# A change to a kernel

A Trainium2 kernel in raw Bass. Each change is traced through the code before it is run; then its result is given, and at the end why.

## The inputs

From the reference program:

~~~python
D_MODEL = 1024
BATCH = 1
SEQ = 256
DEPTH = 4
GRID_W = 64
CTX_LEN = 256
N_MIXERS = 3
N_MLA_LAYERS = (DEPTH + 2) // 3
N_NA_LAYERS = (DEPTH + 1) // 3
N_SWA_LAYERS = DEPTH // 3
D_FF = -(-8 * D_MODEL // (3 * 256)) * 256
NORM_EPS = 1e-6
ROPE_THETA = 10000.0
NEG_INF = -1e30
Q_BLOCK = 128
MLA_HEADS = D_MODEL // 128
MLA_Q_LORA = D_MODEL // 4
MLA_KV_LORA = D_MODEL // 4
MLA_NOPE = 128
MLA_ROPE = 64
MLA_V = 128
NA_HEADS = D_MODEL // 64
NA_HEAD_DIM = 64
NA_WIN_ROWS = 8
NA_WIN_COLS = 16
SWA_HEADS = D_MODEL // 64
SWA_KV_HEADS = SWA_HEADS // 8
SWA_HEAD_DIM = 64
SWA_WINDOW = 128
SWA_BLOCK = 128
kernel_name = "hybrid_mla_na_swa_dit_trunk"
_drawn_inputs = setup_inputs
def setup_inputs(seed: int = 0) -> dict:
    key = jax.random.key(seed)
    keys = iter(jax.random.split(key, 32))
    D = D_MODEL
    def normal(shape, std=1.0):
        return jax.random.normal(next(keys), shape, jnp.float32) * std
    def weight(shape, fan_in, gain=1.0):
        return normal(shape, gain * fan_in ** -0.5)
    def norm_gain(shape):
        return 1.0 + normal(shape, 0.05)
    return {
        "x": normal((BATCH, SEQ, D)),
        "c": normal((BATCH, D)),
        "ctx": normal((BATCH, CTX_LEN, D)),
        "c_ctx": normal((D,)),
        "w_mod": weight((DEPTH, D, 6 * D), D, 0.5),
        "b_mod": normal((DEPTH, 6 * D), 0.02),
        "g_pre_mix": norm_gain((DEPTH, D)),
        "g_post_mix": norm_gain((DEPTH, D)),
        "g_pre_ffn": norm_gain((DEPTH, D)),
        "g_post_ffn": norm_gain((DEPTH, D)),
        "w_ffn_in": weight((DEPTH, D, 2 * D_FF), D),
        "w_ffn_out": weight((DEPTH, D_FF, D), D_FF),
        "mla_w_in": weight((N_MLA_LAYERS, D, MLA_Q_LORA + MLA_KV_LORA + MLA_ROPE), D),
        "mla_g_q": norm_gain((N_MLA_LAYERS, MLA_Q_LORA)),
        "mla_w_uq": weight((N_MLA_LAYERS, MLA_Q_LORA, MLA_HEADS * (MLA_NOPE + MLA_ROPE)), MLA_Q_LORA),
        "mla_g_kv": norm_gain((N_MLA_LAYERS, MLA_KV_LORA)),
        "mla_w_ukv": weight((N_MLA_LAYERS, MLA_KV_LORA, MLA_HEADS * (MLA_NOPE + MLA_V)), MLA_KV_LORA),
        "mla_w_o": weight((N_MLA_LAYERS, MLA_HEADS * MLA_V, D), MLA_HEADS * MLA_V),
        "na_w_qkv": weight((N_NA_LAYERS, D, 3 * NA_HEADS * NA_HEAD_DIM), D),
        "na_rpb": normal((N_NA_LAYERS, NA_HEADS, 2 * NA_WIN_ROWS - 1, 2 * NA_WIN_COLS - 1), 0.1),
        "na_w_o": weight((N_NA_LAYERS, NA_HEADS * NA_HEAD_DIM, D), NA_HEADS * NA_HEAD_DIM),
        "swa_w_qkv": weight((N_SWA_LAYERS, D, (SWA_HEADS + 2 * SWA_KV_HEADS) * SWA_HEAD_DIM), D),
        "swa_sink": normal((N_SWA_LAYERS, SWA_HEADS), 0.5),
        "swa_w_o": weight((N_SWA_LAYERS, SWA_HEADS * SWA_HEAD_DIM, D), SWA_HEADS * SWA_HEAD_DIM),
    }
def setup_inputs(seed=0):
    import zlib
    import numpy as np
    out = dict(_drawn_inputs(seed))
    spreads = {}
    factors = {'mla_g_q': 6.902, 'na_rpb': 8.0, 'swa_sink': 24.796}
    for name, (base, spread) in spreads.items():
        noise = np.random.default_rng([zlib.crc32(name.encode()), seed]).standard_normal(out[name].shape)
        drawn = base * np.exp(spread * noise) if base else spread * noise
        out[name] = jnp.asarray(drawn.astype(out[name].dtype))
    for name, factor in factors.items():
        out[name] = (out[name] * factor).astype(out[name].dtype)
    return out
~~~

## The kernel

This version passes the check below. Parts that the changes do not touch are left out, as marked.

~~~python
import concourse.bass as bass
from concourse import mybir
from contextlib import ExitStack
F32 = mybir.dt.float32
F32R = mybir.dt.float32r
ALU = mybir.AluOpType
ACT = mybir.ActivationFunctionType
AX = mybir.AxisListType
D_MODEL, SEQ, CTX, DEPTH = 1024, 256, 256, 4
TOK = SEQ + CTX
DT = D_MODEL // 128
D_FF = -(-8 * D_MODEL // (3 * 256)) * 256
FT = D_FF // 128
GRID_W, EPS = 64, 1e-6
ROPE_THETA = 10000.0
NEG = -1e30
LORA, NOPE, ROPE = D_MODEL // 4, 128, 64
MLA_HEADS, HEADS, HD, KV_HEADS = D_MODEL // 128, D_MODEL // 64, 64, D_MODEL // 64 // 8
WIN_ROWS, WIN_COLS = 8, 16
GRID_ROWS = SEQ // GRID_W
# ... lines 21 to 28 stand in the diff
MODS = 6 * D_MODEL // 2048
C_ID, C_ROT, C_COS, C_SIN, C_NAM, C_SWAM = 0, 128, 256, 512, 768, 832
C_ONE, C_PD, C_PL, C_EXP, C_FLIP, C_END = 1088, 1216, 1217, 1218, 1226, 1354
class Signal:
    def __init__(self, sem, known):
        self.sem, self.known, self.count = sem, known, 0
    def mark(self, label, by=1):
        self.count += by
        self.known[label] = self.count
        return self.sem, by
    def at(self, label):
        return self.sem, self.value(label)
    def value(self, label):
        return self.known.get(label, 1)
    def paced(self, i, label, step):
        first, later = self.value(label), self.value(label[:-1] + (label[-1] + step,))
        return self.sem, i * (later - first) + first
    def repeated(self, start, turns, step):
        body = self.count - start
        for label, count in list(self.known.items()):
            if start < count <= self.count:
                for i in range(1, turns):
                    self.known[label[:-1] + (label[-1] + i * step,)] = count + i * body
        self.count = start + turns * body
def weight_chunks(w):
# ... lines 54 to 56 left out
    for l in range(DEPTH):
# ... lines 58 to 81 left out
        else:
# ... lines 83 to 85 left out
            for g in range(KV_HEADS):
                kg = cols(w_qkv, (HEADS + g) * HD, HD)
# ... lines 88 to 101 left out
def trunk(nc, a, out, known):
    ctx = ExitStack()
    with ctx:
        def sb(name, shape, dt=F32):
            return ctx.enter_context(nc.sbuf_tensor(name, shape, dt))
        def sig(name):
            return Signal(ctx.enter_context(nc.semaphore(name)), known.setdefault(name, {}))
# ... lines 109 to 114 stand in the diff
        cst = sb("cst", [128, C_END])
        gT, bT, sT = sb("gT", [128, 128]), sb("bT", [128, DEPTH * 48]), sb("sT", [128, 24])
        cpad = sb("cpad", [128, DT, 32])
        modT = sb("modT", [128, 6, DT, 2])
        coefA = sb("coefA", [128, 2, DT, 2])
        coefG = sb("coefG", [128, 2, DT, 2])
# ... lines 121 to 127 stand in the diff
        sink = sb("sink", [128, HEADS])
        base = nc.sbuf_base + (-nc.sbuf_base) % 32
        fence = sb("fence", [128, (FT * TOK * 2 * 4 + 64) // 4])
        def at(name, shape, kib, dt=F32):
            return nc.alloc_sbuf_tensor_at(name, shape, dt, offset=base + kib * 1024)
        aH, aL = at("aH", [128, FT, TOK], 0, F32R), at("aL", [128, FT, TOK], 44, F32R)
        q, k = at("q", [128, DT, TOK], 0), at("k", [128, DT, TOK], 16)
        v = at("v", [128, 4, D_MODEL], 32)
        P = at("P", [128, 3, 2, TOK], 48)
        PT = at("PT", [128, 2, 6, 256], 60)
        BM = at("BM", [128, 2, 2, 256], 72)
        kd = at("kd", [128, 2, TOK], 76)
        latH, latL = at("latH", [128, 4, TOK], 48, F32R), at("latL", [128, 4, TOK], 56, F32R)
# ... lines 141 to 146 stand in the diff
        bank = [ctx.enter_context(nc.psum_tensor(f"bank{i}", [128, 512], F32)) for i in range(8)]
        STAT, RB1, RB2, AUX = bank[4], bank[5], bank[6], bank[7]
        table = nc.dram_tensor("bias_table", (HEADS, BIAS_ROWS * BIAS_COLS), F32, kind="Internal").ap()
        ident, rot = cst[:, C_ID:C_ID + 128], cst[:, C_ROT:C_ROT + 128]
# ... lines 151 to 153 left out
        per_d, per_l, expo = cst[:, C_PD:C_PD + 1], cst[:, C_PL:C_PL + 1], cst[:, C_EXP:C_EXP + 8]
# ... lines 155 to 158 left out
        table_st, stored = sig("table_st"), sig("stored")
        w_hi, w_used = [ctx.enter_context(nc.semaphore(n)) for n in ("w_hi", "w_used")]
        w_lo = [ctx.enter_context(nc.semaphore(f"w_lo{i}")) for i in range(SPLIT)]
        tile_done = sig("tile_done")
        pe_aux = sig("pe_aux")
        pe_s, pe_t, pe_o, pe_mod = sig("pe_s"), sig("pe_t"), sig("pe_o"), sig("pe_mod")
# ... lines 165 to 170 stand in the diff
        for c, (l, what, i, _) in enumerate(chunks):
            first.setdefault((l, what), c)
        load_count, per_slot = [], [0] * RAW
        for c, ch in enumerate(chunks):
# ... lines 175 to 180 left out
        def split_lo(engine, here, c, i=0, step=0):
            if c < len(chunks) and here == (c % SPLIT == SPLIT - 1):
                engine.wait_ge(w_hi, i * step + (c + 1))
                engine.tensor_tensor(wL[:, c % SPLIT, 0:size[c]], wR[:, c % RAW, 0:size[c]],
                                     wH[:, c % SPLIT, 0:size[c]].bitcast(F32), ALU.subtract)\
                    .then_inc(w_lo[c % SPLIT], 1)
# ... lines 187 to 221 left out
        prior = [max([p for p in range(g) if place[p] == place[g]], default=None) for g in range(len(tiles))]
        def psum(key):
            return bank[place[number[key]]]
        whole_with = {}
        for c, (l, what, i, _) in enumerate(chunks):
# ... lines 227 to 236 left out
        def whole(key):
            return (w_used, whole_with[key] + 1) if key in whole_with else tile_done.at(key)
        splits_at = {}
        for c, (l, what, i, _) in enumerate(chunks):
            key = ((l, what, i, 0) if what in ("uq", "ukv") else (l, what, i // 3) if what == "out" else
                   (l, what, 4 * (i // 4)) if what == "v" else (l, what, i))
            if what != "in" and c not in after_norm:
# ... lines 244 to 249 stand in the diff
            return [(0, 0, SEQ)] if l == DEPTH - 1 else [(0, 0, SEQ), (1, SEQ, TOK)]
        def units(l):
            nrt = 2 if l == DEPTH - 1 else 3
            return [(g * nrt + rt, g, rt) for g in range(DT) for rt in range(nrt)]
        def out_turns(l):
            return DT // 2 - 1 - (l == DEPTH - 1)
# ... lines 256 to 264 left out
        def _(sp):
# ... lines 266 to 278 left out
            def load_bias(l, u, g, rt):
# ... lines 280 to 283 left out
                for hh in range(2):
                    for r in range(2):
                        start = (2 * g + hh) * BIAS_ROWS * BIAS_COLS + (GRID_ROWS - 2 - 2 * rt + r) * BIAS_COLS
                        src = bass.AP(table.tensor, start, [[1, GRID_W], [BIAS_COLS, GRID_ROWS], [1, GRID_W]])
# ... lines 288 to 361 left out
        def _(act):
            def split_hi(c, i=0, step=0):
                if c >= len(chunks):
                    return
                act.wait_ge(loaded[c % RAW], i * (step // RAW * 16) + load_count[c])
                if c >= SPLIT:
                    act.wait_ge(w_used, i * step + (c - SPLIT + 1))
                act.activation(wH[:, c % SPLIT, 0:size[c]], wR[:, c % RAW, 0:size[c]], ACT.Copy).then_inc(w_hi, 1)
            def norm_squares(key, t, n):
                act.wait_ge(*x_ready(key, t))
                if t % 2 in sq_reader:
                    act.wait_ge(*sq_reader[t % 2])
                act.activation(sq[:, t % 2, 0:n], x[:, t, 0:n], ACT.Square).then_inc(*a_sq.mark((key, t)))
                sq_reader[t % 2] = pe_aux.at((key, "stat", t))
# ... lines 376 to 386 left out
            def chunk_phase(l, what, after=None):
                c = first[l, what]
                while c < len(chunks) and chunks[c][:2] == (l, what):
                    if c not in after_norm:
                        split_hi(c + AHEAD)
                    if after:
                        after(chunks[c][2])
                    c += 1
# ... lines 395 to 402 left out
            for l in range(DEPTH):
                N = width(l)
# ... lines 405 to 431 left out
                def exps(u, g, rt):
                    for hh in range(H):
# ... lines 434 to 436 left out
                        S = bank[(2 * (u % 2) + hh) if H == 2 else u % 2]
# ... lines 438 to 448 left out
                def evacuate(u, g, rt):
                    for hh in range(H):
# ... lines 451 to 453 left out
                        T = bank[4 + (hh if H == 2 else u % 2)]
                        if rt < 2:
                            dst = PT[:, hh, 0:4, rt * 128:rt * 128 + 128]
                            src = T[:, :].rearrange("p (k n) -> p k n", k=4)
                        else:
                            dst = PT[:, hh, 4:6, :].rearrange("p k (q n) -> p q k n", q=2)
                            src = T[:, :].rearrange("p (q k n) -> p q k n", q=2, k=2)
                        act.activation(dst, src, ACT.Copy).then_inc(*a_pt.mark((l, u, hh)))
                def output(g):
                    act.wait_ge(*pe_o.at((l, g)))
                    act.activation(hH[:, g, 0:N], bank[6][:, 0:N], ACT.Copy).then_inc(*a_h.mark((l, "o", g)))
# ... lines 465 to 468 left out
                    if 0 <= n - 2 < len(todo):
                        evacuate(*todo[n - 2])
                    if n >= 3 and todo[n - 3][2] == last_rt:
                        output(todo[n - 3][1])
# ... lines 473 to 491 stand in the diff
                        c = first[l, "in"] + 2 * j
                        for b in range(2):
                            if c + b not in after_norm:
                                split_hi(c + b + AHEAD, i, 2 * n)
                        act.wait_ge(w_used, i * (2 * n) + (c + 1))
                        if j >= 2:
                            act.wait_ge(*v_ffn.paced(i, (l, "hi", j - 2), n))
                        act.activation(tmp[:, j % 2, 0:N], psum((l, "in", 2 * j))[:, 0:N], ACT.Silu)\
                            .then_inc(*a_gate.mark((l, "silu", j)))
                gates(0, PEELED)
                start = a_gate.count
                with act.Fori(0, TURNS) as i:
                    gates(PEELED, PAIRS, i)
# ... lines 505 to 562 stand in the diff
                    power((l, "lat"), 8)
                    chunk_phase(l, "uq")
                    chunk_phase(l, "ukv")
                else:
                    for what in ("q", "k", "v") if KIND[l] == NA else ("q", "kd", "vs"):
                        chunk_phase(l, what)
                if heads(l) == 2:
                    todo = units(l)
                    bias_units = [w for w in todo if w[2] < 2] if KIND[l] == NA else []
                    def mask_bias(w):
                        n, (u, g, rt) = bias_units.index(w), w
                        pool.wait_ge(*biasloaded[n % 2].at((l, u, 1, 1)))
                        for hh in range(2):
                            b4 = BM[:, n % 2, hh, :].rearrange("p (i n) -> p i n", i=GRID_ROWS)
                            m4 = cst[:, C_NAM:C_NAM + 64].unsqueeze(1).broadcast_to([128, GRID_ROWS, GRID_W])
                            pool.tensor_tensor(b4, b4, m4, ALU.add).then_inc(*g_bias.mark((l, u, hh)))
                    for n, w in enumerate(todo):
# ... lines 580 to 584 left out
                        for qh in range(2 if rt == 2 else 1):
                            cut = slice(0, 512) if rt < 2 else slice(qh * 256, qh * 256 + 256)
                            pool.wait_ge(*v_soft.at((l, "recip", u, 1)))
# ... lines 588 to 650 stand in the diff
                    return gT[:, kind * 32 + l * 8:kind * 32 + l * 8 + 8].unsqueeze(2).broadcast_to([128, DT, 2])
                sc, gt = (1, 2) if which == 0 else (4, 5)
                return (sc, gain(pre)), (gt, gain(post))
            def coef_a(which, l):
                (sc, g), _ = coefficients(which, l)
                dve.scalar_tensor_tensor(coefA[:, which, :, :], modT[:, sc, :, :], 1.0, g, ALU.add, ALU.mult)\
# ... lines 657 to 664 left out
            def mod_columns(m, r):
                dve.wait_ge(*pe_aux.at((m, r, "modT")))
                src = AUX[:, :].rearrange("p (j i u) -> p i j u", j=4, i=4)[:, :, :, 0:2]
# ... lines 668 to 676 left out
            def copy_tile(dst, key, n0=0, n1=512):
                ahead(key)
                dve.wait_ge(*whole(key))
                dve.tensor_copy(dst, psum(key)[:, n0:n1]).then_inc(*v_copy.mark(key))
            def rotate(tl, key):
                dve.wait_ge(*pe_aux.at((key, "rot")))
                if rotated:
                    dve.wait_ge(*v_step.at((rotated[-1], "r3")))
                dve.tensor_tensor(tmp[:, 0, 0:256], AUX[:, 0:256], sin, ALU.mult).then_inc(*v_step.mark((key, "r1")))
                dve.tensor_tensor(tl, tl, cos, ALU.mult).then_inc(*v_step.mark((key, "r2")))
                dve.wait_ge(*v_step.at((key, "r2")))
                dve.tensor_tensor(tl, tl, tmp[:, 0, 0:256], ALU.add).then_inc(*v_step.mark((key, "r3")))
                rotated.append(key)
            rotated = []
            dve.wait_ge(*pe_aux.at("small"))
            dve.tensor_copy(gT[:, :], bank[0][:, 0:128]).then_inc(*v_copy.mark("g"))
            dve.tensor_copy(bT[:, :].rearrange("p (u n) -> p u n", u=2),
                            bank[0][:, 128:320].rearrange("p (u n) -> p u n", u=2)).then_inc(*v_copy.mark("b"))
            dve.tensor_copy(sT[:, :], bank[0][:, 320:344]).then_inc(*v_copy.mark("small"))
            for t in range(DT):
                dve.wait_ge(*pe_aux.at(("x", t)))
                dve.tensor_copy(x[:, t, :], bank[1 + t % 3][:, :]).then_inc(*v_x.mark(((0, "mix"), t)))
            mod_rows(0, 0)
            mod_columns(0, 0)
# ... lines 701 to 709 stand in the diff
                        copy_tile(lat[:, t, :], (l, "lat", t))
                    copy_tile(kpe[:, :], (l, "pe", 0))
                    dve.wait_ge(*pe_aux.at((l, "latstat", 3)))
                    dve.tensor_scalar(mean[:, :], STAT[:, 0:8], EPS, None, ALU.add).then_inc(*v_norm.mark(((l, "lat"), "mean")))
                    for t in range(4):
                        dve.wait_ge(*pe_aux.at(((l, "lat"), "bcast", t // 2)))
                        if t >= 2:
                            dve.wait_ge(*v_h.at((l, "latlo", t - 2)))
                        col = (0 if t < 2 else 4) + 2 * j + t % 2
                        dve.scalar_tensor_tensor(tmp[:, t % 2, :], lat[:, t, :], sT[:, col:col + 1],
                                                 (RB1 if t < 2 else RB2)[:, :], ALU.mult, ALU.mult)\
                            .then_inc(*v_h.mark((l, "latn", t)))
                        dve.wait_ge(*a_h.at((l, "latn", t)))
                        dve.tensor_tensor(latL[:, t, :], tmp[:, t % 2, :], latH[:, t, :].bitcast(F32), ALU.subtract)\
                            .then_inc(*v_h.mark((l, "latlo", t)))
                    rotated.clear()
                    dve.wait_ge(*v_h.at((l, "latlo", 3)))
# ... lines 727 to 741 left out
                elif KIND[l] == NA:
                    for t in range(DT):
                        src = psum((l, "q", t))
# ... lines 745 to 771 left out
                def maxima(u, g, rt):
                    for hh in range(H):
                        S = bank[(2 * (u % 2) + hh) if H == 2 else u % 2]
# ... lines 775 to 844 left out
                dve.wait_ge(*v_mod.at((l, "G", 1)))
                def outputs(what, which):
                    for t in range(DT):
# ... lines 848 to 869 stand in the diff
                def products(j0, n, i=0):
                    for j in range(j0, j0 + n):
                        c = first[l, "in"] + 2 * j
# ... lines 873 to 878 left out
                        dve.wait_ge(w_used, i * (2 * n) + (c + 2))
                        dve.wait_ge(*a_gate.paced(i, (l, "silu", j), n))
                        if j >= 2:
                            dve.wait_ge(*v_ffn.paced(i, (l, "lo", j - 2), n))
                        dve.tensor_tensor(sq[:, j % 2, 0:N], up, tmp[:, j % 2, 0:N], ALU.mult)\
                            .then_inc(*v_ffn.mark((l, "a", j)))
                        dve.tensor_tensor(inner[0], up, tmp[:, j % 2, 0:N], ALU.mult).then_inc(*v_ffn.mark((l, "hi", j)))
                        dve.wait_ge(*v_ffn.paced(i, (l, "hi", j), n))
                        dve.tensor_tensor(inner[1], sq[:, j % 2, 0:N], inner[0].bitcast(F32), ALU.subtract)\
                            .then_inc(*v_ffn.mark((l, "lo", j)))
                products(0, PEELED)
                start = v_ffn.count
                with dve.Fori(0, TURNS) as i:
                    products(PEELED, PAIRS, i)
# ... lines 893 to 899 stand in the diff
                    dve.tensor_copy(xrow[:, i, half * 512:half * 512 + 512], bank[2 * i + half][:, :])\
                        .then_inc(*v_copy.mark(("out", i, half)))
        @block.tensor
        def _(pe):
            mm = nc.tensor.matmul
# ... lines 905 to 915 left out
            def stats(key, t, n, col=per_d):
                for b in range(n // 128):
                    last = mm(STAT[:, b:b + 1], sq[:, t % 2, b * 128:b * 128 + 128], col,
                              start=(t == 0 and b == 0), stop=(t == DT - 1), skip_group_check=True)
                last.then_inc(*pe_aux.mark((key, "stat", t)))
                if t == DT - 1:
                    pe_aux.known[key, "stats"] = pe_aux.count
            def broadcast(key, n, dst, col=0, label=("bcast",)):
                pe.wait_ge(*g_norm.at(key))
                for b in range(n // 128):
                    last = mm(dst[:, b * 128:b * 128 + 128], rstd[:, col + b:col + b + 1].broadcast_to([128, 128]),
                              ident, start=True, stop=True)
                last.then_inc(*pe_aux.mark((key,) + label))
            def norm_x(key, n):
                for t in range(DT):
# ... lines 931 to 943 stand in the diff
                else:
                    pe.wait_ge(*g_h.at((key, t)))
            def column_tile(c, key, n, mH, mL, i=0, step=0):
                if step:
                    pe.wait_ge(*v_ffn.paced(i, frees[prior[number[key]]][0][1], step // 2))
# ... lines 949 to 952 left out
                for kt in range(DT):
                    last = three(psum(key)[:, 0:n], wh[:, kt, :], wl[:, kt, :], mH[:, kt, 0:n], mL[:, kt, 0:n],
                                 kt == 0, kt == DT - 1)
                last.then_inc(w_used, 1)
            def mod_product(part):
# ... lines 958 to 962 left out
                for i in range(4):
                    last = mm(AUX[32 * i:32 * i + 32, :], cpad[:, kt, :], modw[:, n % 2, i * 512:i * 512 + 512],
# ... lines 965 to 967 left out
            def mod_transpose(m, r):
                pe.wait_ge(*v_mod.at((m, r, "rows")))
                for i in range(4):
                    last = nc.tensor.transpose(AUX[:, i * 128:i * 128 + 128], modrow[:, i * 128:i * 128 + 128], ident)
# ... lines 972 to 985 left out
            for t in range(DT):
                if t >= 3:
                    pe.wait_ge(*v_x.at(((0, "mix"), t - 3)))
                for i in range(4):
                    last = nc.tensor.transpose(bank[1 + t % 3][:, i * 128:i * 128 + 128],
# ... lines 991 to 997 left out
            for l in range(DEPTH):
                N = width(l)
                key = (l, "mix")
                def first_two(what, n, ready):
# ... lines 1002 to 1005 left out
                    for kt in range(DT):
                        ready(kt)
                        for i in range(2):
                            if kt == 0:
                                pe.wait_ge(*lo_of(c + i))
                            last = three(psum((l, what, i))[:, 0:n], w[i][0][:, kt, :], w[i][1][:, kt, :],
# ... lines 1012 to 1020 left out
                def ready(kt):
# ... lines 1022 to 1099 left out
                else:
# ... lines 1101 to 1120 left out
                    for tok in range(4):
                        cut = slice(tok * 128, tok * 128 + 128)
                        for kt in range(DT):
                            last = three(psum(tk)[:, cut], hH[:, kt, cut], hL[:, kt, cut], wh[:, kt, :], wl[:, kt, :],
# ... lines 1125 to 1137 left out
                def scores(u, g, rt):
# ... lines 1139 to 1146 left out
                    for q0, s0, s1 in todo_q:
                        k0 = 0 if rt < 2 else 256
                        for hh in range(H):
                            S = bank[(2 * (u % 2) + hh) if H == 2 else u % 2]
                            if KIND[l] == MLA:
                                r = slice(64 * (g % 2), 64 * (g % 2) + 64)
                                mm(S[:, s0:s1], q[:, g, q0:q0 + 128], k[:, g, k0:512], start=True, stop=False)
                                last = mm(S[:, s0:s1], qpe[r, g // 2, q0:q0 + 128], kpe[r, k0:512], start=False, stop=True)
                            else:
                                r = slice(64 * hh, 64 * hh + 64)
                                keys = k[r, g, k0:512] if KIND[l] == NA else kd[r, g // 4, k0:512]
                                last = mm(S[:, s0:s1], q[r, g, q0:q0 + 128], keys, start=True, stop=True)
                            if s1 == 512:
                                last.then_inc(*pe_s.mark((l, u, hh)))
                def transposes(u, g, rt):
                    nq = 2 if rt == 2 else 1
                    for hh in range(H):
# ... lines 1164 to 1167 left out
                        T = bank[4 + (hh if H == 2 else u % 2)]
# ... lines 1169 to 1171 left out
                        for b in range(4):
                            last = nc.tensor.transpose(T[:, b * 128:b * 128 + 128], P[:, u % 3, hh, b * 128:b * 128 + 128],
                                                       flip if KIND[l] == NA and rt < 2 else ident)
                        last.then_inc(*pe_t.mark((l, u, hh)))
                def values(g):
# ... lines 1177 to 1182 left out
                    for part in range(1 if N == SEQ else 2):
                        tiles_k = [(kt, kt) for kt in range(4)] if part == 0 else [(2, 4), (3, 5)]
                        for i, (kt, pt) in enumerate(tiles_k):
                            for hh in range(H):
# ... lines 1187 to 1190 left out
                                last = mm(bank[6][hh * m:hh * m + m, part * 256:part * 256 + 256], vh, PT[:, hh, pt, :],
                                          start=(i == 0), stop=(i == len(tiles_k) - 1))
                    last.then_inc(*pe_o.mark((l, g)))
                for n in range(len(todo) + 3):
# ... lines 1195 to 1199 left out
                        transposes(*todo[n - 2])
                    if 1 <= n <= len(todo) and parts[n - 1][2] == DT - 1:
                        mod_transpose(*parts[n - 1][:2])
                    if n < len(todo):
# ... lines 1204 to 1211 stand in the diff
                    column_tile(first[l, "in"] + j, (l, "in", j), N, hH, hL)
                with pe.Fori(0, TURNS) as i:
                    for j in range(2 * PEELED, 2 * PEELED + 2 * PAIRS):
                        column_tile(first[l, "in"] + j, (l, "in", j), N, hH, hL, i, 2 * PAIRS)
                def out_tiles(t0, n, i=0):
                    for t in range(t0, t0 + n):
                        if t < 2:
                            free_bank((l, "out", t))
                        else:
                            for s in (v_copy, a_sq):
                                pe.wait_ge(*s.paced(i, (l, "out", t - 2), n))
                        for kg in range(3):
# ... lines 1224 to 1227 left out
                            if t == 0:
                                pe.wait_ge(*v_ffn.at((l, "lo", 8 * kg + kn - 1)))
                            for kt in range(kn):
                                kk = 8 * kg + kt
                                last = three(psum((l, "out", t))[:, 0:N], wh[:, kt, :], wl[:, kt, :],
                                             aH[:, kk, 0:N], aL[:, kk, 0:N], kk == 0, kk == FT - 1)
                            last.then_inc(w_used, 1)
                out_tiles(0, 2)
                with pe.Fori(0, out_turns(l)) as i:
# ... lines 1237 to 1245 stand in the diff
                for half in range(2):
                    for b in range(4):
                        last = nc.tensor.transpose(bank[2 * i + half][:, b * 128:b * 128 + 128],
                                                   x[:, 4 * half + b, i * 128:i * 128 + 128], ident)
                    last.then_inc(*pe_aux.mark(("out", i, half)))
# ... lines 1251 to 1300 left out
~~~

## The check

Each version is built for the chip and then run in the instruction-level simulator with its race detector on. The run must end, and the outputs must be finite and agree with the reference within bounds. A version can fail by a data race, a semaphore race, a deadlock, NaN or inf, wrong values, a read of memory that it has not written, or a refusal by the build. The simulator fills memory that was never written with NaN and refuses most reads of bytes that still belong to an earlier tile.

## Change 1, to the kernel above

~~~diff
--- before.py
+++ after.py
@@ -21,8 +21,10 @@
 BIAS_ROWS = 2 * GRID_ROWS - 1
 BIAS_COLS = 2 * GRID_W - 1
 MLA, NA, SWA = 0, 1, 2
+YY, XX, XG, GG = 0, 1, 2, 3
 KIND = [i % 3 for i in range(DEPTH)]
 RAW, SPLIT, AHEAD = 3, 3, 2
+LEAD = 3
 PAIRS = 6
 TURNS = (FT - 2) // PAIRS
 PEELED = FT - TURNS * PAIRS
@@ -109,6 +111,7 @@
         x = sb("x", [128, DT, TOK])
         y = sb("y", [128, DT, TOK])
         modw = y[:, :, :].rearrange("p t n -> p (t n)").rearrange("p (s n) -> p s n", s=2)
+        h_base = nc.sbuf_base + (-nc.sbuf_base) % 32
         hH, hL = sb("hH", [128, DT, TOK], F32R), sb("hL", [128, DT, TOK], F32R)
         wR = sb("wR", [128, RAW, 1024])
         wH, wL = sb("wH", [128, SPLIT, 1024], F32R), sb("wL", [128, SPLIT, 1024], F32R)
@@ -121,7 +124,7 @@
         sq = sb("sq", [128, 2, TOK])
         modrow = sq[:, 1, :]
         tmp = sb("tmp", [128, 2, TOK])
-        acc = sb("acc", [128, TOK])
+        sums = sb("sums", [128, 12])
         mean, rstd = sb("mean", [128, 8]), sb("rstd", [128, 8])
         mx, ngm = sb("mx", [128, 2, 2, 2]), sb("ngm", [128, 2, 2, 2])
         esum, rsum, esnk = sb("esum", [128, 2, 2, 2]), sb("rsum", [128, 2, 2, 2]), sb("esnk", [128, 2, 2, 2])
@@ -141,6 +144,8 @@
         lat = at("lat", [128, 4, TOK], 64)
         qpe = at("qpe", [128, 4, TOK], 76)
         kpe = at("kpe", [128, TOK], 84)
+        dots = {"o": at("dots_o", [128, 4, 3, TOK], 0),
+                "out": nc.alloc_sbuf_tensor_at("dots_out", [128, 4, 3, TOK], F32, offset=h_base)}
         xrow = at("xrow", [128, 4, D_MODEL], 0)
         grow, brow, srow = at("grow", [128, 128], 16), at("brow", [96, 2, 128], 17), at("srow", [24, 128], 18)
         zero = at("zero", [HEADS, BIAS_ROWS * BIAS_COLS], 20)
@@ -165,6 +170,7 @@
         a_sq, a_h, a_gate, a_exp, a_pt, a_misc = [sig(n) for n in ("a_sq", "a_h", "a_gate", "a_exp", "a_pt", "a_misc")]
         v_copy, v_x, v_h, v_norm, v_step, v_mod = [sig(n) for n in ("v_copy", "v_x", "v_h", "v_norm", "v_step", "v_mod")]
         v_soft, v_ffn = sig("v_soft"), sig("v_ffn")
+        v_dot, g_dot = sig("v_dot"), sig("g_dot")
         g_norm, g_x, g_h, g_soft, g_bias, g_misc = [sig(n) for n in ("g_norm", "g_x", "g_h", "g_soft", "g_bias", "g_misc")]
         chunks = weight_chunks(a)
         first = {}
@@ -244,6 +250,10 @@
                 splits_at.setdefault(key, []).append(c)
         def x_ready(key, t):
             return g_x.at((key, t)) if t % 2 and key != (0, "mix") else v_x.at((key, t))
+        def kinds(l, what):
+            return (XX, YY, XG, GG) if (l, what) != (DEPTH - 1, "out") else (YY,)
+        def slot_of(what, kind, t):
+            return dots[what][:, kind, 0 if t == 0 else 1 + t % 2, :]
         def width(l):
             return SEQ if l == DEPTH - 1 else TOK
         def spans(l):
@@ -473,19 +483,21 @@
                 sq_reader[1] = pe_aux.at(modparts(l)[-1][:2] + ("modT",))
                 def squares(what):
                     def after(t):
-                        if t >= 2:
-                            act.wait_ge(*v_step.at((l, what, "acc", t - 2)))
-                        elif sq_reader.get(t % 2):
-                            act.wait_ge(*sq_reader[t % 2])
-                        act.wait_ge(*v_copy.at((l, what, t)))
-                        act.activation(sq[:, t % 2, 0:N], psum((l, what, t))[:, 0:N], ACT.Square)\
-                            .then_inc(*a_sq.mark((l, what, t)))
-                        sq_reader[t % 2] = v_step.at((l, what, "acc", t))
+                        for kind in kinds(l, what):
+                            if kind == XG:
+                                continue
+                            if t >= 3:
+                                act.wait_ge(*v_dot.at((l, what, kind, t - 2)))
+                            else:
+                                act.wait_ge(w_used, first[l, what] + 1)
+                            if kind != XX:
+                                act.wait_ge(*v_copy.at((l, what, t)))
+                            src = {XX: x[:, t, 0:N], YY: psum((l, what, t))[:, 0:N], GG: y[:, t, 0:N]}[kind]
+                            act.activation(slot_of(what, kind, t)[:, 0:N], src, ACT.Square)\
+                                .then_inc(*a_sq.mark((l, what, t) if kind == YY else (l, what, kind, t)))
                     return after
                 chunk_phase(l, "o", squares("o"))
                 split_hi(first[l, "in"] + AHEAD)
-                for t in range(DT):
-                    norm_squares((l, "ffn"), t, N)
                 norm_h((l, "ffn"), 1, N, spans(l))
                 def gates(j0, n, i=0):
                     for j in range(j0, j0 + n):
@@ -505,58 +517,62 @@
                 a_gate.repeated(start, TURNS, PAIRS)
                 sq_reader[0] = v_ffn.at((l, "lo", FT - 2))
                 sq_reader[1] = v_ffn.at((l, "lo", FT - 1))
-                def out_squares(t0, n, i=0):
-                    for t in range(t0, t0 + n):
-                        for kg in range(3):
-                            split_hi(first[l, "out"] + 3 * t + kg + AHEAD, i, 3 * n)
-                        if t0 == 0:
-                            squares("out")(t)
-                        else:
-                            act.wait_ge(*v_step.paced(i, (l, "out", "acc", t - 2), n))
-                            act.wait_ge(*v_copy.paced(i, (l, "out", t), n))
-                            act.activation(sq[:, t % 2, 0:N], psum((l, "out", t))[:, 0:N], ACT.Square)\
-                                .then_inc(*a_sq.mark((l, "out", t)))
-                out_squares(0, 2)
-                start = a_sq.count
-                with act.Fori(0, out_turns(l)) as i:
-                    out_squares(2, 2, i)
-                a_sq.repeated(start, out_turns(l), 2)
-                for t in range(2 + 2 * out_turns(l), DT, 2):
-                    out_squares(t, 2)
-                sq_reader[0], sq_reader[1] = [v_step.at((l, "out", "acc", DT - 2 + b)) for b in range(2)]
-                if l < DEPTH - 1:
-                    split_hi(first[l, "out"] + 3 * DT + AHEAD)
-                    for t in range(DT):
-                        norm_squares((l + 1, "mix"), t, TOK)
+                for t in range(DT):
+                    for kg in range(3):
+                        split_hi(first[l, "out"] + 3 * t + kg + AHEAD)
+                    squares("out")(t)
+                split_hi(first[l, "out"] + 3 * DT + AHEAD)
         @block.gpsimd
         def _(pool):
-            def chunk_phase(l, what):
+            def dot(l, what, t, n):
+                if t == DT - 1 or XG not in kinds(l, what):
+                    return
+                pool.wait_ge(*v_copy.at((l, what, t)))
+                if t >= 3:
+                    pool.wait_ge(*g_dot.at((l, what, "sum", t - 2)))
+                pool.tensor_tensor(slot_of(what, XG, t)[:, 0:n], x[:, t, 0:n], y[:, t, 0:n], ALU.mult)\
+                    .then_inc(*g_dot.mark((l, what, "sum", 0) if t == 0 else (l, what, t)))
+                if t:
+                    pool.wait_ge(*g_dot.at((l, what, t)))
+                    total = dots[what][:, XG, 0, 0:n]
+                    pool.tensor_tensor(total, total, slot_of(what, XG, t)[:, 0:n], ALU.add)\
+                        .then_inc(*g_dot.mark((l, what, "sum", t)))
+            def chunk_phase(l, what, after=None):
                 c = first[l, what]
                 while c < len(chunks) and chunks[c][:2] == (l, what):
                     if c not in after_norm:
                         split_lo(pool, False, c + AHEAD)
+                    if after:
+                        after(chunks[c][2])
                     c += 1
-            def power(key, n=4):
+            def power(key, n=4, c=0):
                 pool.wait_ge(*v_norm.at((key, "mean")))
-                pool.tensor_tensor(rstd[:, 0:n], mean[:, 0:n], expo8[:, 0:n], ALU.pow).then_inc(*g_norm.mark(key))
+                pool.tensor_tensor(rstd[:, c:c + n], mean[:, c:c + n], expo8[:, 0:n], ALU.pow).then_inc(*g_norm.mark(key))
+            def lo(key, t, n):
+                pool.wait_ge(*v_h.at((key, "hi", t)))
+                pool.tensor_tensor(hL[:, t, 0:n], y[:, t, 0:n], hH[:, t, 0:n].bitcast(F32), ALU.subtract)\
+                    .then_inc(*g_h.mark((key, t)))
+            def add_y(key, t, n):
+                pool.wait_ge(*v_step.at((key, "gy", t)))
+                pool.tensor_tensor(x[:, t, 0:n], x[:, t, 0:n], y[:, t, 0:n], ALU.add).then_inc(*g_x.mark((key, t)))
             def norm_lo(key, n):
                 for t in range(0, DT, 2):
-                    pool.wait_ge(*v_h.at((key, "hi", t)))
-                    pool.tensor_tensor(hL[:, t, 0:n], y[:, t, 0:n], hH[:, t, 0:n].bitcast(F32), ALU.subtract)\
-                        .then_inc(*g_h.mark((key, t)))
-            def add_y(key, n):
-                for t in range(1, DT, 2):
-                    pool.wait_ge(*v_step.at((key, "gy", t)))
-                    pool.tensor_tensor(x[:, t, 0:n], x[:, t, 0:n], y[:, t, 0:n], ALU.add).then_inc(*g_x.mark((key, t)))
+                    lo(key, t, n)
+            def add_and_lo(key, n):
+                add_y(key, 1, n)
+                for t in range(0, DT, 2):
+                    if t + 3 < DT:
+                        add_y(key, t + 3, n)
+                    lo(key, t, n)
             pool.memset(cpad[:, :, :], 0.0).then_inc(*g_misc.mark("cpad"))
             pool.memset(zero[:, :], 0.0).then_inc(*g_misc.mark("zero"))
             expo8 = cst[:, C_EXP:C_EXP + 8]
             for c in range(AHEAD + 1):
                 split_lo(pool, False, c)
             power((0, "mix"))
+            norm_lo((0, "mix"), TOK)
             for l in range(DEPTH):
                 N = width(l)
-                norm_lo((l, "mix"), TOK)
                 if KIND[l] == MLA:
                     chunk_phase(l, "lat")
                     chunk_phase(l, "pe")
@@ -588,63 +604,81 @@
                             pool.tensor_scalar(P[:, u % 3, 1, cut], P[:, u % 3, 1, cut],
                                                rsum[:, u % 2, 1, qh:qh + 1], None, ALU.mult)\
                                 .then_inc(*g_soft.mark((l, u, 1, qh)))
-                chunk_phase(l, "o")
+                chunk_phase(l, "o", lambda t: dot(l, "o", t, N))
+                split_lo(pool, False, first[l, "in"] + AHEAD)
                 power((l, "post", "o"))
-                split_lo(pool, False, first[l, "in"] + AHEAD)
-                add_y((l, "ffn"), N)
-                power((l, "ffn"))
-                norm_lo((l, "ffn"), N)
+                power((l, "ffn"), 4, 4)
+                add_and_lo((l, "ffn"), N)
                 c = first[l, "in"]
                 for c in range(c + 1, c + 2 * PEELED):
                     split_lo(pool, False, c + AHEAD)
                 with pool.Fori(0, TURNS) as i:
                     for b in range(2 * PAIRS):
                         split_lo(pool, False, c + 1 + b + AHEAD, i, 2 * PAIRS)
-                c = first[l, "out"]
-                for c in range(c, c + 6):
-                    split_lo(pool, False, c + AHEAD)
-                with pool.Fori(0, out_turns(l)) as i:
-                    for b in range(6):
-                        split_lo(pool, False, c + 1 + b + AHEAD, i, 6)
-                for c in range(c + 1 + 6 * out_turns(l), first[l, "out"] + 3 * DT):
-                    split_lo(pool, False, c + AHEAD)
+                for t in range(DT):
+                    for kg in range(3):
+                        split_lo(pool, False, first[l, "out"] + 3 * t + kg + AHEAD)
+                    dot(l, "out", t, N)
+                split_lo(pool, False, first[l, "out"] + 3 * DT + AHEAD)
                 power((l, "post", "out"))
-                split_lo(pool, False, first[l, "out"] + 3 * DT + AHEAD)
-                add_y((l + 1, "mix"), N)
                 if l < DEPTH - 1:
-                    power((l + 1, "mix"))
+                    power((l + 1, "mix"), 4, 4)
+                    add_and_lo((l + 1, "mix"), N)
+                else:
+                    for t in range(1, DT, 2):
+                        add_y((DEPTH, "mix"), t, N)
         @block.vector
         def _(dve):
             def mean_eps(key, src, n):
                 dve.wait_ge(*pe_aux.at((key, "stats")))
                 dve.tensor_scalar(mean[:, 0:n // 128], src[:, 0:n // 128], EPS, None, ALU.add)\
                     .then_inc(*v_norm.mark((key, "mean")))
-            def residual(key, post, n):
+            def residual(key, t, n):
+                dve.tensor_tensor(y[:, t, 0:n], y[:, t, 0:n], RB1[:, 0:n], ALU.mult)\
+                    .then_inc(*v_step.mark((key, "gy", t)))
+                if t % 2 == 0:
+                    dve.wait_ge(*v_step.at((key, "gy", t)))
+                    dve.tensor_tensor(x[:, t, 0:n], x[:, t, 0:n], y[:, t, 0:n], ALU.add)\
+                        .then_inc(*v_x.mark((key, t)))
+            def modulated(key, t, n):
+                if t < DT:
+                    dve.wait_ge(*x_ready(key, t))
+                    dve.tensor_tensor(y[:, t, 0:n], x[:, t, 0:n], RB2[:, 0:n], ALU.mult)\
+                        .then_inc(*v_h.mark((key, "xr", t)))
+                if t >= 2 and t % 2 == 0:
+                    dve.wait_ge(*a_h.at((key, "h", t - 2)))
+                    dve.tensor_copy(hH[:, t - 2, 0:n], y[:, t - 2, 0:n]).then_inc(*v_h.mark((key, "hi", t - 2)))
+                elif t >= 2:
+                    dve.wait_ge(*a_h.at((key, t - 2)))
+                    dve.tensor_tensor(hL[:, t - 2, 0:n], y[:, t - 2, 0:n], hH[:, t - 2, 0:n].bitcast(F32),
+                                      ALU.subtract).then_inc(*v_h.mark((key, "lo", t - 2)))
+            def mean_of_sum(key, post, n):
+                nb = n // 128
+                xx, xg, gg, r = sums[:, 0:nb], sums[:, 4:4 + nb], sums[:, 8:8 + nb], rstd[:, 0:nb]
+                dve.tensor_scalar(xx, STAT[:, 4:4 + nb], EPS, None, ALU.add).then_inc(*v_norm.mark((key, "xx")))
+                dve.tensor_copy(sums[:, 4:12], STAT[:, 8:16]).then_inc(*v_norm.mark((key, "sums")))
+                dve.wait_ge(*g_norm.at(post))
+                dve.wait_ge(*v_norm.at((key, "sums")))
+                dve.tensor_tensor(gg, gg, r, ALU.mult).then_inc(*v_norm.mark((key, 1)))
+                dve.wait_ge(*v_norm.at((key, 1)))
+                dve.scalar_tensor_tensor(xg, xg, 2.0, gg, ALU.mult, ALU.add).then_inc(*v_norm.mark((key, 2)))
+                dve.wait_ge(*v_norm.at((key, 2)))
+                dve.tensor_tensor(xg, xg, r, ALU.mult).then_inc(*v_norm.mark((key, 3)))
+                dve.wait_ge(*v_norm.at((key, 3)))
+                dve.tensor_tensor(xx, xx, xg, ALU.add).then_inc(*v_norm.mark((key, 4)))
+                dve.wait_ge(*v_norm.at((key, 4)))
+                dve.tensor_scalar(mean[:, 4:4 + nb], xx, EPS, None, ALU.max).then_inc(*v_norm.mark((key, "mean")))
+            def sandwich(key, post, n):
                 mean_eps(post, STAT, n)
+                mean_of_sum(key, post, n)
                 dve.wait_ge(*pe_aux.at((post, "bcast")))
-                for t in range(DT):
-                    dve.tensor_tensor(y[:, t, 0:n], y[:, t, 0:n], RB1[:, 0:n], ALU.mult)\
-                        .then_inc(*v_step.mark((key, "gy", t)))
-                    if t % 2 == 0:
-                        dve.wait_ge(*v_step.at((key, "gy", t)))
-                        dve.tensor_tensor(x[:, t, 0:n], x[:, t, 0:n], y[:, t, 0:n], ALU.add)\
-                            .then_inc(*v_x.mark((key, t)))
-            def modulate(key, n):
-                mean_eps(key, STAT, n)
+                for t in range(LEAD):
+                    residual(key, t, n)
                 dve.wait_ge(*pe_aux.at((key, "bcast")))
                 for t in range(DT + 2):
-                    if t < DT:
-                        if t % 2:
-                            dve.wait_ge(*x_ready(key, t))
-                        dve.tensor_tensor(y[:, t, 0:n], x[:, t, 0:n], RB2[:, 0:n], ALU.mult)\
-                            .then_inc(*v_h.mark((key, "xr", t)))
-                    if t >= 2 and t % 2 == 0:
-                        dve.wait_ge(*a_h.at((key, "h", t - 2)))
-                        dve.tensor_copy(hH[:, t - 2, 0:n], y[:, t - 2, 0:n]).then_inc(*v_h.mark((key, "hi", t - 2)))
-                    elif t >= 2:
-                        dve.wait_ge(*a_h.at((key, t - 2)))
-                        dve.tensor_tensor(hL[:, t - 2, 0:n], y[:, t - 2, 0:n], hH[:, t - 2, 0:n].bitcast(F32),
-                                          ALU.subtract).then_inc(*v_h.mark((key, "lo", t - 2)))
+                    if t + LEAD < DT:
+                        residual(key, t + LEAD, n)
+                    modulated(key, t, n)
             def coefficients(which, l):
                 pre, post = (0, 1) if which == 0 else (2, 3)
                 def gain(kind):
@@ -701,9 +735,12 @@
             split_lo(dve, True, AHEAD)
             coef_a(0, 0)
             dve.wait_ge(*v_mod.at((0, "A", 0)))
+            mean_eps((0, "mix"), STAT, TOK)
+            dve.wait_ge(*pe_aux.at(((0, "mix"), "bcast")))
+            for t in range(DT + 2):
+                modulated((0, "mix"), t, TOK)
             for l in range(DEPTH):
                 N = width(l)
-                modulate((l, "mix"), TOK)
                 j = l // 3
                 if KIND[l] == MLA:
                     for t in range(4):
@@ -848,22 +885,28 @@
                         if t == 0:
                             dve.wait_ge(*pe_mod.at(parts[-1]))
                         ahead((l, what, t))
+                        if t >= 2:
+                            for kind in kinds(l, what):
+                                if kind != XG:
+                                    dve.wait_ge(*a_sq.at((l, what, t - 1) if kind == YY else (l, what, kind, t - 1)))
+                                    if t >= 3:
+                                        dve.wait_ge(*v_dot.at((l, what, kind, t - 2)))
+                                    total = dots[what][:, kind, 0, 0:N]
+                                    dve.tensor_tensor(total, total, slot_of(what, kind, t - 1)[:, 0:N], ALU.add)\
+                                        .then_inc(*v_dot.mark((l, what, kind, t - 1)))
                         dve.wait_ge(*whole((l, what, t)))
                         for s, t0, t1 in spans(l):
                             dve.tensor_scalar(y[:, t, t0:t1], psum((l, what, t))[:, t0:t1],
                                               coefG[:, which, t, s:s + 1], None, ALU.mult)\
                                 .then_inc(*v_copy.mark((l, what, t)))
-                        dve.wait_ge(*a_sq.at((l, what, t)))
-                        if t == 0:
-                            dve.tensor_copy(acc[:, 0:N], sq[:, 0, 0:N]).then_inc(*v_step.mark((l, what, "acc", 0)))
-                        else:
-                            dve.wait_ge(*v_step.at((l, what, "acc", t - 1)))
-                            dve.tensor_tensor(acc[:, 0:N], acc[:, 0:N], sq[:, t % 2, 0:N], ALU.add)\
-                                .then_inc(*v_step.mark((l, what, "acc", t)))
+                    if XG in kinds(l, what):
+                        t = DT - 1
+                        dve.wait_ge(*v_copy.at((l, what, t)))
+                        dve.tensor_tensor(slot_of(what, XG, t)[:, 0:N], x[:, t, 0:N], y[:, t, 0:N], ALU.mult)\
+                            .then_inc(*v_dot.mark((l, what, XG, t)))
                 outputs("o", 0)
                 split_lo(dve, True, first[l, "in"] + AHEAD)
-                residual((l, "ffn"), (l, "post", "o"), N)
-                modulate((l, "ffn"), N)
+                sandwich((l, "ffn"), (l, "post", "o"), N)
                 if l < DEPTH - 1:
                     coef_a(0, l + 1)
                     dve.wait_ge(*v_mod.at((l + 1, "A", 0)))
@@ -893,7 +936,13 @@
                 v_ffn.repeated(start, TURNS, PAIRS)
                 outputs("out", 1)
                 split_lo(dve, True, first[l, "out"] + 3 * DT + AHEAD)
-                residual((l + 1, "mix"), (l, "post", "out"), N)
+                if l < DEPTH - 1:
+                    sandwich((l + 1, "mix"), (l, "post", "out"), N)
+                else:
+                    mean_eps((l, "post", "out"), STAT, N)
+                    dve.wait_ge(*pe_aux.at(((l, "post", "out"), "bcast")))
+                    for t in range(DT):
+                        residual((DEPTH, "mix"), t, N)
             for i in range(2):
                 for half in range(2):
                     dve.wait_ge(*pe_aux.at(("out", i, half)))
@@ -931,13 +980,27 @@
                     pe.wait_ge(*a_sq.at((key, t)))
                     stats(key, t, n)
                 broadcast(key, n, RB2)
-            def norm_y(l, what, n):
-                key = (l, "post", what)
-                pe.wait_ge(*v_step.at((l, what, "acc", DT - 1)))
-                for b in range(n // 128):
-                    last = mm(STAT[:, b:b + 1], acc[:, b * 128:b * 128 + 128], per_d, start=True, stop=True)
-                last.then_inc(*pe_aux.mark((key, "stats")))
-                broadcast(key, n, RB1)
+            def norms(l, what, n, key):
+                started = False
+                for of_tile in (False, True):
+                    for kind in kinds(l, what):
+                        t = DT - 1 if of_tile else DT - 2
+                        if kind != XG:
+                            ready = v_dot.at((l, what, kind, t)) if not of_tile else \
+                                a_sq.at((l, what, t) if kind == YY else (l, what, kind, t))
+                        else:
+                            ready = v_dot.at((l, what, XG, t)) if of_tile else g_dot.at((l, what, "sum", t))
+                        pe.wait_ge(*ready)
+                        src = slot_of(what, kind, t if of_tile else 0)
+                        for b in range(n // 128):
+                            col = 4 * kind + b
+                            last = mm(STAT[:, col:col + 1], src[:, b * 128:b * 128 + 128], per_d, start=not started,
+                                      stop=of_tile, skip_group_check=True)
+                            started = True
+                last.then_inc(*pe_aux.mark(((l, "post", what), "stats")))
+                broadcast((l, "post", what), n, RB1)
+                if key:
+                    broadcast(key, n, RB2, 4)
             def h_ready(key, t):
                 if t % 2:
                     pe.wait_ge(*v_h.at((key, "lo", t)))
@@ -1204,8 +1267,7 @@
                         mod_product(parts[n])
                 pe.wait_ge(*v_h.at((l, "olo", DT - 1)))
                 col_phase("o", N, hH, hL)
-                norm_y(l, "o", N)
-                norm_x((l, "ffn"), N)
+                norms(l, "o", N, (l, "ffn"))
                 fk = (l, "ffn")
                 first_two("in", N, lambda kt: h_ready(fk, kt))
                 for j in range(2, 2 * PEELED):
@@ -1237,9 +1299,7 @@
                     out_tiles(2, 2, i)
                 for t in range(2 + 2 * out_turns(l), DT, 2):
                     out_tiles(t, 2)
-                norm_y(l, "out", N)
-                if l < DEPTH - 1:
-                    norm_x((l + 1, "mix"), TOK)
+                norms(l, "out", N, (l + 1, "mix") if l < DEPTH - 1 else None)
             for t in range(DT):
                 pe.wait_ge(*x_ready((DEPTH, "mix"), t))
             for i in range(2):
~~~

### Trace

1. Hunks in order.
 - Constants: kind indices `YY, XX, XG, GG` = 0..3 and `LEAD = 3`.
 - `h_base` is recorded before `hH`; `acc` goes and `sums` [128,12] comes.
 - `dots["o"]` [128,4,3,512] sits at fence offset 0, `dots["out"]` at `h_base`; semaphores `v_dot`, `g_dot`.
 - `kinds`, `slot_of`.
 - ScalarE: squares of x, psum and y go into slots; `norm_squares` for ffn and the next mix is removed; the out loop is unrolled.
 - GpSimd: `dot`, split `power`, `add_y`/`lo` interleaved, out loop unrolled.
 - VectorE: `residual`/`modulated` per tile, `mean_of_sum`, `sandwich`; running totals and a last x·y product in `outputs`.
 - TensorE: `norms` writes STAT columns 0..15, then broadcasts to RB1 and RB2.

2. Space. One `dots` buffer is 4·3·512·4 = 24576 bytes. `dots["o"]` covers fence KiB 0 to 24, over q (0..16) and half of k (16..32), below v at 32 and P at 48. `dots["out"]` covers 24 of the 32 KiB of hH and hL. SBUF growth is 48 bytes against 2048 removed. It closes.

3. Do the first slot writes hit live data? For t < 3 ScalarE does `act.wait_ge(w_used, first[l, what] + 1)`. The first o or out chunk is then finished, and matmuls complete in program order, so all readers of q and k (or of hH/hL as the "in" operands) are finished. VectorE and GpSimd first touch the slots after `whole` or `v_copy`, which are later. Closed by that wait.

4. x reads. The removed `norm_squares` carried ScalarE's `x_ready` wait. The XX square has no such wait. VectorE waited `x_ready(key, t)` for every tile before `xr`, TensorE waited for the resulting h, and ScalarE waits on TensorE's `w_used`. Ordered by that chain.

5. Slot rotation: `0 if t == 0 else 1 + t % 2` gives t=0→0, 1→2, 2→1, 3→2, 4→1, 5→2, 6→1, 7→2. For the squares, ScalarE at t=3 waits `v_dot.at((l, what, kind, 1))`, the add that read slot 2. At t=7 it waits for v_dot of tile 5. VectorE at t=2 adds slot 2 (tile 1) into slot 0 after a_sq of tile 1, and at t=7 adds tile 6. Tile 7 stays in slot 2 for TensorE. This closes for XX, YY and GG.

6. XG in GpSimd. At t=0 the product goes to slot 0. At t=3 the wait is `g_dot.at((l, what, "sum", 1))`, at t=5 sum 3, at t=6 sum 4. Each add waits for its product, and the next product's sum wait is two behind. Between adds into slot 0, the add at t waits for product t, which was issued after sum t-1. Is sum t-1 complete? The add's own wait for product t covers it, since product t follows sum t-1 on GpSimd. It closes.

7. XG for tile 7 is on VectorE: `dve.wait_ge(*v_copy.at((l, what, t)))`, then `dve.tensor_tensor(slot_of(what, XG, t)[:, 0:N], x..., y..., ALU.mult)`. The slot is 1 + 7%2 = 2. The previous user of XG slot 2 is GpSimd at t=5: its product writes it and its `total` add reads it, signalling g_dot sum 5. Does anything make VectorE wait for sum 5? The printed `outputs` waits on pe_mod, `ahead`, a_sq, v_dot, `whole` and v_copy, never on g_dot. The block `if kind != XG` skips XG. Only an indirect path can close it.

8. Indirect path in "o". One chunk per tile; GpSimd at index j runs `split_lo(pool, False, c + AHEAD)` and then `dot(j)`.
 - Tile 7's matmuls need the low part of chunk 7. If it belongs to GpSimd, it is split at index 5, before `dot(5)`. If chunk 7 belongs to VectorE (`c % SPLIT == SPLIT - 1`), the newest GpSimd split needed is still older.
 - Chunk 8's split, at index 6, would follow `dot(5)`, but tile 7 does not need it.
 - VectorE's own split at tile 7, chunk 9 at most, waits w_hi. ScalarE's chunk 9 needs the raw slot that held chunk 6, split by GpSimd at index 4 if at all.
 - The a_sq waits reach tile 6 only, and ScalarE waits on v_dot and v_copy, not g_dot.
 So no printed line puts GpSimd's `dot(5)` before VectorE's write of slot 2. The bodies of `ahead`, `col_phase` and `free_bank` are left out; their known waits are weight and bank signals. The shared-port lock between the two engines is arbitration, not ordering. This is an unordered write against a write and a read on the same 2 KiB of every partition.

9. The same place in "out". Three chunks per tile; tile 7 needs chunks 21 to 23. At t=6 GpSimd splits chunks 20, 21 and 22 except the one with residue 2, and these come after `dot(5)`. At least one of 21 and 22 is GpSimd's, so TensorE's wait on its w_lo follows `dot(5)` in GpSimd's queue, on each core's own partitions. That case is covered indirectly. In layer 3 "out" only YY exists. The hole is in "o", first met in layer 0.

10. How close in time? GpSimd per tile has two adds of 512 and at most one split of 1024; tile 7 comes two tiles of matmuls after v_copy of tile 5. The values may well come out right, but the check runs a race detector, and the order is missing whatever the timing.

11. STAT. `start=not started` is set on the first matmul only; it clears the bank over all four quadrants, later columns overwrite, and the second pass adds. At N=256, `STAT[:, 8:16]` also copies columns 10, 11, 14 and 15, which hold earlier finite data from bank 4 transposes; the copies are not used, since slices stop at nb=2. It closes.

12. Sum algebra: mean(x²) + r(2·xg + r·gg) with STAT groups YY 0, XX 4, XG 8, GG 12; `sums[:, 4:12]` takes XG then GG. Correct. `power(..., 4, 4)` writes rstd 4..8 and the broadcast uses col=4.

13. RB1 is now read by `residual` for tiles up to 7 while TensorE may begin the first "in" tiles after h of tile 0. Whether such a tile lies in bank 5 is in the omitted `place` lines; no verdict rests on it. RB1 and RB2 are banks 5 and 6, so those two do not conflict.

14. Loop pacing: out tiles use `s.paced` over v_copy and a_sq. a_sq marks rise by 3 per tile (XX, YY, GG), 6 per two tiles, or 1 per tile in layer 3: affine, correct. No cycle of waits was found.

15. Weighing: numbers, space and deadlock close. The remaining fault is VectorE's tile 7 x·y product in "o", which reuses XG slot 2 without waiting for g_dot sum 5. The forecast is a data race in the first layer's "o" phase.

Verdict before the run: it fails with a data race (chance of passing: 24 in 100).

### Result

The version failed with a data race.

~~~text
RaceCondition: Single-core race (core 0)
WRITE(dots_o_63) without proper synchronization with prior op READ(dots_o_63) which is Pool instruction #38, but this WRITE is only synchronized with Pool instructions through #34.
Prior Instruction I-3890 :  PL TensorTensor wait:S[g_dot]>=10 out=[dt.float32@dots_o_63_set+3072:[[6144, 128], [1, 512]]] in=[dt.float32@dots_o_63_set+3072:[[6144, 128], [1, 512]], dt.float32@dots_o_63_set+4096:[[6144, 128], [1, 512]]] op=AluOpType.add  update:S[g_dot]++1
Current Instruction I-5364 : DVE TensorTensor wait:S[v_copy]>=52 out=[dt.float32@dots_o_63_set+4096:[[6144, 128], [1, 512]]] in=[dt.float32@x_set+3584:[[4096, 128], [1, 512]], dt.float32@y_set+3584:[[4096, 128], [1, 512]]] op=AluOpType.mult  update:S[v_dot]++1
~~~

## Trying a fix

Step 7 found it: I-5364 is VectorE's tile 7 product into XG slot 2 (+4096), waiting only on `v_copy`. I-3890 is Pool's tile 5 sum, reading that slot after `g_dot` 10. The repair needs a wait for `(l, what, "sum", 5)`, count 11, before that product.

~~~diff
--- before.py
+++ after.py
@@ -902,4 +902,5 @@
                     if XG in kinds(l, what):
                         t = DT - 1
+                        dve.wait_ge(*g_dot.at((l, what, "sum", t - 2)))
                         dve.wait_ge(*v_copy.at((l, what, t)))
                         dve.tensor_tensor(slot_of(what, XG, t)[:, 0:N], x[:, t, 0:N], y[:, t, 0:N], ALU.mult)\
~~~

The wait puts tile 5's product and sum before the overwrite, in "o" and in "out". Both need only earlier copies and splits, so no cycle of waits arises, and no count or space changes. The main risk is a fault hidden so far: residuals still read RB1 while TensorE may start the first "in" tiles, and the bank placement is left out. The later phases have not yet been checked, so a pass is likely but not sure. Chance of passing: 72 in 100.

The patched version passed the check.

The run confirms that the wait closes the reported race and that no other fault stops the check; it does not show whether "out" needed it, and the patched version was not run on a chip. This is a cure. It gives up the freedom of tile 7's product to run before sum 5. "Both need only earlier copies and splits" is false: tile 5's product also waits for `g_dot` sum 3, and its sum for that product. The RB1 risk rested on left-out placement.

## Why change 1 failed

The deciding rule is in the Trainium skill's architecture overview: engines run in parallel, and unsynchronised access to the same memory is a real hazard. Before the change GpSimd had no part in these sums: ScalarE wrote the squares into `sq` after waiting for VectorE's "acc" of tile t - 2. On a real chip the values could come out wrong if GpSimd lags, but no run on a chip is shown.

The trace in hindsight. The forecast before the run was right. Step 7 decided it, and step 8 looked for an indirect order in "o" and found none. Step 10 is false in a side remark: it says "GpSimd per tile has two adds of 512", but `dot` issues one `ALU.mult` and one `ALU.add` for tiles 1 to 6, one `ALU.mult` for tile 0 and nothing for tile 7. The finding does not rest on it. Step 8 left the bodies of `ahead`, `col_phase` and `free_bank` open; "only synchronized with Pool instructions through #34" settles that they give no order up to #38. Step 9 rests on TensorE's wait in left-out lines and stays untested, since the patched version adds the wait for "out" too.

To carry over. When a turn of a rotating slot moves to another engine, check that its write is ordered after the previous accesses to the slot, by a wait of its own or by a chain of waits, and not just after its own inputs.
